# A change to a kernel

A Trainium2 kernel in raw Bass. Each change is traced through the code before it is run; then its result is given, and at the end why.

## The inputs

From the reference program:

~~~python
D_MODEL = 1024
BATCH = 1
SEQ = 512
DEPTH = 1
FOX_HEADS = 4
FOX_HEAD_DIM = D_MODEL // 16
RET_HEADS = 4
RET_HEAD_DIM = D_MODEL // 16
GDN_HEADS = 4
GDN_HEAD_DIM = D_MODEL // 8
FOX_WIDTH = FOX_HEADS * FOX_HEAD_DIM
RET_WIDTH = RET_HEADS * RET_HEAD_DIM
GDN_WIDTH = GDN_HEADS * GDN_HEAD_DIM
D_MIX = FOX_WIDTH + RET_WIDTH + GDN_WIDTH
Q_BLOCK = 128
RET_CHUNK = 128
GDN_CHUNK = 64
CONV_WIDTH = 4
RET_ANGLE_BASE = 10000.0
N_GROUPS = 4
EXPERTS_PER_GROUP = 8
TOP_K_EXPERTS = 2
EXPERT_FF = D_MODEL // 4
NORM_EPS = 1e-6
IN_SPLITS = (FOX_WIDTH, FOX_WIDTH, FOX_WIDTH, FOX_HEADS,
             RET_WIDTH, RET_WIDTH, RET_WIDTH, RET_WIDTH,
             GDN_WIDTH, GDN_WIDTH, GDN_WIDTH, GDN_WIDTH, GDN_HEADS, GDN_HEADS)
D_IN = sum(IN_SPLITS)
kernel_name = "hybrid_fox_retnet_gdn_hmoe"
F32 = jnp.float32
~~~

The reference program's inputs, by name, type and shape:

~~~text
x: float32 [1, 512, 1024]
norm1_w: float32 [1, 1024]
w_in: float32 [1, 1024, 3852]
fox_forget_bias: float32 [1, 4]
gdn_conv_w: float32 [1, 4, 1536]
gdn_a_log: float32 [1, 4]
gdn_dt_bias: float32 [1, 4]
gdn_norm_w: float32 [1, 128]
w_out: float32 [1, 1024, 1024]
norm2_w: float32 [1, 1024]
router_group_w: float32 [1, 1024, 4]
router_group_b: float32 [1, 4]
router_expert_w: float32 [1, 1024, 32]
router_expert_b: float32 [1, 4, 8]
expert_w1: float32 [1, 4, 8, 1024, 256]
expert_w3: float32 [1, 4, 8, 1024, 256]
expert_w2: float32 [1, 4, 8, 256, 1024]
final_norm_w: float32 [1024]
~~~

## The kernel

This version passes the check below. Parts that the changes do not touch are left out, as marked.

~~~python
from contextlib import ExitStack
import math
import numpy as np
import concourse.bass as bass
from concourse import mybir
F32 = mybir.dt.float32
F32R = mybir.dt.float32r
BF16 = mybir.dt.bfloat16
I32 = mybir.dt.int32
U32 = mybir.dt.uint32
ACT = mybir.ActivationFunctionType
ALU = mybir.AluOpType
AX_X = mybir.AxisListType.X
P = 128
D = 1024
S = 512
T = S // P
KC = D // P
HK = KC // 2
NH = 4
HD = 64
GW = NH * P
# ... lines 23 to 30 left out
LEVELS = 6
HB = P // 2
FQ, FK, FV, FFG = 0, 256, 512, 768
RQ, RK, RV, RG = 772, 1028, 1284, 1540
GQ, GK, GV, GZ, GA, GB = 1796, 2308, 2820, 3332, 3844, 3848
WMAX = 260
GROUPS = [("n", "zb", GZ + 260, 260), ("n", "fv", FV, 260),
# ... lines 38 to 42 left out
NIN = len(GROUPS)
GR_IN = 2 * NIN
# ... lines 45 to 52 left out
PART_DONE, _at = {}, 0
for _g, (_n, _i, _parts, _, _, _, _kind) in enumerate(GRANULES):
    _at += _i < _parts - 1
    PART_DONE[_g] = _at if _i < _parts - 1 else ("y", _n, (T if _kind == "n" else 2) - 1)
AFTER = {g: [] for g in range(GR_IN)}
for _i in range(NIN):
    AFTER[2 * _i + 1].append(("evac", _i))
AFTER[3].append(("gates",))
AFTER[5].append(("gcum",))
AFTER[7][:0] = [("vt", 0), ("vt", 1)]
AFTER[9][:0] = [("vt", 2), ("vt", 3)]
AFTER[14].append(("ss", 0))
AFTER[15] += [("ssT", 0), ("dec", 0), ("dec", 1)]
AFTER[16] += [("ss", 1), ("kt", 0), ("kt", 1), ("ssT", 1), ("kt", 2), ("ktv", 0), ("ktv", 1), ("ktv", 2), ("decx", 0)]
AFTER[17] += [("kt", 3), ("ktv", 3), ("prep", 0), ("prep", 1)]
AFTER[18].append(("xt", 0))
for _i in range(LEVELS):
    AFTER[18 + _i].append(("lv", 0, _i))
AFTER[23] += [("dec", 2), ("dec", 3), ("decx", 2)]
AFTER[24] += [("fin", 0), ("prep", 2), ("prep", 3)]
AFTER[25].append(("xt", 1))
for _i in range(LEVELS - 1):
# ... lines 75 to 81 stand in the diff
OO = {0: 0, 2: 1, 4: 2, 6: 3}
RS = {0: (0, 0), 1: (0, 2), 3: (2, 0), 4: (2, 2)}
RO = {2: 0, 5: 1}
RT = {3: 0, 6: 1}
MT = [4, 5, 6, 7, 2, 3]
PW = [S - j * P for j in range(T)]
POFF = [sum(PW[:j]) for j in range(T)]
def tensor_orders():
    a, b = [("par",)], [("xT", t, i) for t in range(T) for i in range(2)]
    for g in range(GR_IN):
        if g % 2 == 0:
            kind = GROUPS[g // 2][0]
            a += [("y", g // 2, n) for n in range(T if kind == "n" else 2)]
        for task in AFTER[g]:
            if task[0] == "vt":
                b.append(task)
            elif task[0] == "gcum":
                b.append(task)
            elif task[0] in ("ss", "ssT"):
                b.append(task)
            elif task[0] == "kt":
                b.append(task)
            elif task[0] == "prep":
                b += [(n, task[1]) for n in ("bB", "KK", "QK")]
            elif task[0] == "xt":
                b += [("XT", 2 * task[1]), ("XT", 2 * task[1] + 1)]
            elif task[0] == "lv":
# ... lines 109 to 111 left out
                    b += [("UT", 2 * pr, lv), ("UT", 2 * pr + 1, lv)]
                b += [("Xp" if lv < LEVELS - 1 else "Up", 2 * pr + i, lv) for i in range(2)]
            elif task[0] == "fin":
                for t in (2 * task[1], 2 * task[1] + 1):
# ... lines 116 to 121 stand in the diff
            a += [("fT", k - 1, i) for i in range(2)]
        if k >= 2:
            a.append(("fO", k - 2))
        if k in WS:
            b.append(("wS", WS[k]))
        if k in OO:
            b.append(("o", OO[k]))
            if OO[k] < T - 1:
                b.append(("Sp", OO[k]))
# ... lines 131 to 133 left out
        if k in RO:
            b.append(("rO", RO[k]))
        if k in RT:
# ... lines 137 to 157 stand in the diff
for _name, _n in [("ident", P), ("eps", 1), ("eps128", 1), ("ones", P), ("iota", CAP), ("tok1", T), ("thr", 8),
                  ("desc", NE), ("gdesc", NG), ("rankm", P), ("tri", P), ("strict", P), ("negmask", P), ("nM1", HB), ("id64", HB),
                  ("cos", T * 32), ("sin", T * 32), ("nM", (LEVELS - 1) * HB), ("dm", NH * S)]:
    CONST[_name] = (_at, _n)
    _at += _n
NCONST = _at
# ... lines 164 to 206 left out
def build(nc, consts, x, n1w, w_in, foxb, convw, alog, dtb, gnw, w_out, n2w, rgw, rgb, rew, reb,
# ... lines 208 to 213 left out
    RM = R2 + 29 * KB
# ... lines 215 to 220 left out
    with ExitStack() as ctx:
        def at(name, shape, offset, dt=F32):
            return nc.alloc_sbuf_tensor_at(name, shape, dt, offset=BASE + offset)
        def sem(name):
            return ctx.enter_context(nc.semaphore(name))
# ... lines 226 to 258 left out
        mix = at("mix", [P, T, D], RM)
# ... lines 260 to 262 left out
        oret = at("oret", [P, T, 256], R7)
# ... lines 264 to 288 left out
        gB = [gb01[:, 0], gb01[:, 1]] + [mix[:, 2 * i:2 * i + 2, 0:256].rearrange("p a (b n) -> p a b n", b=2) for i in range(2)]
# ... lines 290 to 300 left out
        vb = at("vb", [P, T, NH, P], R3 + 16 * KB)
        kbg = at("kbg", [P, T, NH, P], R3 + 24 * KB)
# ... lines 303 to 310 left out
        ssn, rn, ssx4 = keep[:, 88:104], keep[:, 104:120], keep[:, 120:136]
# ... lines 312 to 325 left out
        full = [sem(f"full{i}") for i in range(8)]
        free = [sem(f"free{i}") for i in range(8)]
        s_const = sem("s_const"); s_const2 = sem("s_const2"); s_n1 = sem("s_n1"); s_cw = sem("s_cw"); s_par = sem("s_par")
        s_x = [sem(f"s_x{t}") for t in range(T)]
        raw_full = [sem(f"raw_full{i}") for i in range(3)]
        whi_done = sem("whi_done"); wlo_done = sem("wlo_done"); half_used = sem("half_used")
        ssx_done = sem("ssx_done"); xn_done = sem("xn_done"); hhi_done = sem("hhi_done")
        act_self = sem("act_self"); dve_self = sem("dve_self"); pool_self = sem("pool_self")
        tap0_done = sem("tap0_done"); silu_done = sem("silu_done")
        z_in = sem("z_in"); gexp_in = sem("gexp_in"); gexp_done = sem("gexp_done"); gates_done = sem("gates_done")
# ... lines 336 to 342 stand in the diff
        rot_done = sem("rot_done")
        sx_ready = sem("sx_ready"); pe_ready = sem("pe_ready"); pf_ready = sem("pf_ready"); foxh_done = sem("foxh_done"); gsq_read = sem("gsq_read"); scores_read = sem("scores_read")
        zg_done = sem("zg_done"); sqr_done = sem("sqr_done"); ssr_done = sem("ssr_done"); rtr_done = sem("rtr_done")
        mixr_done = sem("mixr_done"); mixg_done = sem("mixg_done"); rk_done = sem("rk_done"); silu2_done = sem("silu2_done"); s_x2 = sem("s_x2in")
        s_out = sem("s_out")
# ... lines 348 to 359 left out
        def wait_full(e, name):
            b, n = BANK[name]
            e.wait_ge(full[b], n + 1)
        def wait_read(e, name):
            b, n = BANK[name]
            e.wait_ge(free[b], n + 1)
        def release(ins, name):
            return ins.then_inc(free[BANK[name][0]], 1)
        tcol = {"v0": 8, "v1": 10, "k0": 4, "k1": 6, "q0": 0, "q1": 2}
        CONVN = {"v0": 0, "v1": 2, "k0": 4, "k1": 6, "q0": 8, "q1": 10}
# ... lines 370 to 428 left out
        s_rw = sem("s_rw"); ss2_done = sem("ss2_done"); s_h2d = sem("s_h2d")
        rf_done = sem("rf_done"); one_set = sem("one_set"); pass_done = sem("pass_done"); rw_ready = sem("rw_ready"); lg_used = sem("lg_used"); ssp_done = sem("ssp_done"); ssp_sum = sem("ssp_sum"); r2_done = sem("r2_done")
        rexp_in = sem("rexp_in"); rexp_done = sem("rexp_done")
        m_done = sem("m_done"); route_done = sem("route_done")
        slots_freed = sem("slots_freed")
        w1_full = [sem(f"w1_full{i}") for i in range(4)]
        w3_full = [sem(f"w3_full{i}") for i in range(4)]
        w2_full = [sem(f"w2_full{i}") for i in range(3)]
        sel_ready = sem("sel_ready"); idx_full = sem("idx_full"); idx_ready = sem("idx_ready"); gathered = [sem(f"gathered{i}") for i in range(3)]
        xt_full = sem("xt_full"); xt_ready = sem("xt_ready"); up_full = sem("up_full"); gate_full = sem("gate_full"); sa_ready = sem("sa_ready"); loop_self = sem("loop_self"); next_rank = sem("next_rank"); pool_step = sem("pool_step")
        hid_ready = sem("hid_ready"); ht_full = sem("ht_full"); ht_ready = sem("ht_ready")
        oyA = sem("oyA"); oyB = sem("oyB"); scattered = [sem(f"scattered{i}") for i in range(2)]; s_fn = sem("s_fn")
        s_y = [sem(f"s_y{t}") for t in range(T)]
        s_zero = sem("s_zero"); zero_set = sem("zero_set"); gw_ready = sem("gw_ready"); tok_ready = sem("tok_ready"); rows_half = sem("rows_half"); w3_half = sem("w3_half"); fn_full = sem("fn_full"); w1_half = sem("w1_half")
        selt_full = sem("selt_full"); last_full = sem("last_full"); yy_done = sem("yy_done")
        FNB = (1, 2)
        LAST = [(0, 3), (4, 7), (5, 6), (0, 3)]
        acc_done = sem("acc_done")
        ssf_done = sem("ssf_done"); fin_done = sem("fin_done")
# ... lines 448 to 464 left out
        def _(sp):
# ... lines 466 to 469 left out
            sp.dma_start(n1b[:, :], n1w[0:1, :].broadcast_to([P, D])).then_inc(s_n1, 16)
            tokens(1)
            def granule(g):
                if g >= 3:
                    sp.wait_ge(wlo_done, g - 2)
                _, _, _, chunks, c0, w, _ = GRANULES[g]
                src = w_in[0] if g < GR_IN else w_out[0]
                sp.dma_start(part(raw[g % 3], g),
                             src[chunks[0] * P:(chunks[-1] + 1) * P, c0:c0 + w].rearrange("(c p) n -> p c n", p=P)
                             ).then_inc(raw_full[g % 3], 16)
# ... lines 480 to 536 left out
            wait_full(sp, ("fO", NFOX - 1))
# ... lines 538 to 540 left out
            sp.wait_ge(mixg_done, NH)
# ... lines 542 to 548 left out
            wait_read(sp, ("mT", MT[-1]))
            load_w1(1)
            load_w3(1)
            for n in range(NOUT):
# ... lines 553 to 555 left out
                for t in range(T):
                    wait_read(sp, ("y", NIN + n, t))
# ... lines 558 to 613 left out
        def _(pe):
            order = {0: list(ORDER_A), 1: list(ORDER_B)}
            def begin(name):
                b, n = BANK[name]
                assert order[b // 4].pop(0) == name, name
                if n:
                    pe.wait_ge(free[b], n)
# ... lines 621 to 631 stand in the diff
                    ps = begin(name) if at == 0 else psum(name)
                    if g == 0:
                        wait_read(pe, ("xT", b, 0))
                        wait_read(pe, ("xT", b, 1))
                    for c, kc in enumerate(chunks):
                        if kind == "n":
                            tk = slice(b * P, (b + 1) * P)
                            o = ps[:, 0:w]
                            terms = ((hHi[:, kc, tk], hi[:, c, :]), (hHi[:, kc, tk], lo[:, c, :]),
                                     (hLo[:, kc, tk], hi[:, c, :]))
                        else:
                            ch = slice(b * P, (b + 1) * P)
                            o = ps[:, :]
                            terms = ((hi[:, c, ch], hHi[:, kc, :]), (hi[:, c, ch], hLo[:, kc, :]),
                                     (lo[:, c, ch], hHi[:, kc, :]))
                        for i, (l, r) in enumerate(terms):
                            m = pe.matmul(o, l, r, start=(at == 0 and c == 0 and i == 0),
# ... lines 649 to 655 stand in the diff
            def four(name, f):
                ps = begin(name)
                for h in range(NH):
# ... lines 659 to 661 left out
            def blocks(name, f, parts=(UP, DN)):
                ps = begin(name)
                for h in range(NH):
                    for r in parts:
# ... lines 666 to 669 left out
            def task(k):
# ... lines 671 to 728 left out
                elif k[0] == "fin":
                    for i in range(2):
                        t = 2 * k[1] + i
                        wait_read(pe, ("Up", t, LEVELS - 1))
                        pe.wait_ge(kt_done, NH)
                        four(("wT", t), lambda h, o: mm(o, kbg[:, t, h, :], Um[i][:, h, :]))
                        four(("u0", t), lambda h, o: mm(o, Um[i][:, h, :], vb[:, t, h, :]))
# ... lines 736 to 745 left out
            for g in range(GR_IN):
                granule(g, between=lambda b: turn_tokens(b + 2) if g == 0 and b + 2 < T else None)
                for k in AFTER[g]:
                    task(k)
            for i in range(4):
                src = rq if i < 2 else rk
# ... lines 752 to 758 stand in the diff
                    two = [begin(("fS", k, i)) for i in range(2)]
                    for i in range(2):
                        hp = slice(i * HD, (i + 1) * HD)
# ... lines 762 to 764 left out
                if k in WS:
                    n = WS[k]
                    wait_read(pe, ("Sp", n - 1))
                    four(("wS", n), lambda h, o: mm(o, kbg[:, n, h, :], St[:, h, :]))
                if k in OO:
# ... lines 770 to 772 left out
                    wait_read(pe, ("wS", n) if n else ("u0", 0))
# ... lines 774 to 810 left out
                if 1 <= k <= NFOX:
                    pr, t = FOX[k - 1]
# ... lines 813 to 819 left out
                if k >= 2:
                    pr, t = FOX[k - 2]
                    name = ("fO", k - 2)
# ... lines 823 to 825 left out
                    for j in range(t + 1):
                        for i in range(2):
                            h = 2 * pr + i
# ... lines 829 to 836 stand in the diff
                        pe.wait_ge(mixr_done, 1)
                    elif c >= 4:
                        pe.wait_ge(mixg_done, c - 3)
                    four(("mT", c), lambda t, o: pe.transpose(o, mix[:, t, c * P:(c + 1) * P], ident))
            for q, chunks in enumerate(QUARTERS):
# ... lines 842 to 850 stand in the diff
                    wait_read(pe, ("y", NIN + n, t))
                four(("hT", c), lambda t, o: pe.transpose(o, x2[:, t, c * P:(c + 1) * P], ident))
            def logits(n, i):
                c = out_chunks(n)[i]
                ps = begin(("lg",)) if c == 0 else psum(("lg",))
# ... lines 856 to 862 left out
            def turn_last(t):
                wait_read(pe, ("y", NIN + NOUT - 1, t))
# ... lines 865 to 1029 left out
        def _(act):
# ... lines 1031 to 1038 left out
            def squares(t):
# ... lines 1040 to 1043 left out
                act.activation(ssx[:, t:t + 1], ssx[:, t:t + 1], ACT.Sqrt, scale=1.0 / D, bias=eps).then_inc(ssx_done, 1)
# ... lines 1045 to 1062 left out
            def evac(n):
                kind, what, _, w = GROUPS[n]
# ... lines 1065 to 1118 left out
            def task(k):
                if k[0] == "evac":
                    evac(k[1])
                elif k[0] == "gates":
                    act.wait_ge(gexp_in, 1)
                    act.activation(e8, az, ACT.Exp, scale=-1.0)
                    act.activation(eb.rearrange("p (t n) -> p t n", t=T), GAB[:, :, 4:8], ACT.Exp, scale=-1.0)
                    act.activation(ea, PAL[:, :], ACT.Exp).then_inc(gexp_done, 1)
                elif k[0] == "gcum":
                    act.wait_ge(cum_done, 2)
                    act.activation(egc, cum[:, 0:16], ACT.Exp)
                    act.activation(egl, cum[:, 16:32], ACT.Exp)
                    act.activation(etl, tl, ACT.Exp).then_inc(cexp_done, 1)
                elif k[0] == "ssT" and k[1] == 1:
                    act.wait_ge(ss_read, 2)
                    act.activation(rks, ssk, ACT.Sqrt, bias=eps)
                    act.activation(rqs[:, :], ssq, ACT.Sqrt, scale=float(P), bias=const("eps128")).then_inc(root_done, 1)
                elif k[0] == "decx":
# ... lines 1137 to 1144 stand in the diff
                        wait_full(act, name)
                        release(act.activation(Xc[t % 2], vb4(name), ACT.Copy), name)
                elif k[0] == "silu":
                    act.wait_ge(z_in, 3)
                    act.activation(mix[:, :, 256:D], mix[:, :, 256:D], ACT.Silu).then_inc(silu2_done, 1)
                    act.activation(PDT[0:1, 0:1], eps[0:1, :], ACT.Exp)
                elif k[0] == "lv" and k[2]:
                    for i in range(2):
                        name = ("UT", 2 * k[1] + i, k[2])
                        wait_full(act, name)
                        if k[2] < LEVELS - 1:
                            release(act.activation(Uc[i], vb4(name), ACT.Copy), name)
                        else:
                            act.activation(Um[i][UP, :, UP], vb4(name, UP), ACT.Copy)
                            release(act.activation(Um[i][DN, :, DN], vb4(name, DN), ACT.Copy), name)
                elif k[0] == "fin":
                    for t in (2 * k[1], 2 * k[1] + 1):
                        for name, dst, sc in ((("wT", t), kbg, -1.0), (("u0", t), vb, 1.0)):
                            wait_full(act, name)
# ... lines 1164 to 1176 stand in the diff
            for i in range(4):
                name = ("rT", i)
                wait_full(act, name)
                release(act.activation((rqT if i < 2 else rkT)[:, i % 2, :], psum(name)[:, :], ACT.Copy), name)
            for k in range(KSTEPS):
                if k < NFOX:
                    pr, t = FOX[k]
                    w = (t + 1) * P
                    for i in range(2):
# ... lines 1186 to 1189 left out
                        act.activation(Pf[k % 2][i][:, 0:w], Sx[k % 2][i][:, 0:w], ACT.Exp, scale=HD ** -0.5,
                                       bias=nmx[:, u:u + 1], accum_out=rs[:, u:u + 1]).then_inc(pe_ready, 1)
                if k in OO:
# ... lines 1193 to 1195 left out
                    j = act.activation(kbg[:, n, :, :], psum(name)[:, :].rearrange("p (h n) -> p h n", h=NH), ACT.Copy)
                    release(j, name)
# ... lines 1198 to 1206 left out
                if 1 <= k <= NFOX:
                    pr, t = FOX[k - 1]
                    for i in range(2):
                        name = ("fT", k - 1, i)
                        wait_full(act, name)
                        if k >= 3:
                            wait_full(act, ("fO", k - 3))
# ... lines 1214 to 1225 left out
            act.activation(ssx4, ssx4, ACT.Sqrt, scale=1.0 / HD, bias=eps).then_inc(rtr_done, 1)
# ... lines 1227 to 1233 left out
            def squares_and_columns(n):
                for t in range(T):
                    wait_read(act, ("y", NIN + n, t))
# ... lines 1237 to 1257 left out
            act.activation(ss2, ss2, ACT.Sqrt, scale=1.0 / D, bias=eps).then_inc(ss2_done, 1)
            act.wait_ge(rexp_in, 1)
            act.activation(gd, gd, ACT.Exp).then_inc(rexp_done, 1)
            act.wait_ge(rexp_in, 2)
            act.activation(e2, mm1, ACT.Exp).then_inc(rexp_done, 1)
# ... lines 1263 to 1284 left out
            for t in range(T):
# ... lines 1286 to 1288 left out
                act.activation(ssf[:, t:t + 1], ssf[:, t:t + 1], ACT.Sqrt, scale=1.0 / D, bias=eps).then_inc(ssf_done, 1)
        @block.gpsimd
        def _(pool):
# ... lines 1292 to 1300 left out
            def bc(m):
                return m.unsqueeze(1).broadcast_to([P, NH, P])
            weight_low(0)
            weight_low(1)
            def task(k):
                if k[0] == "prep":
# ... lines 1307 to 1315 stand in the diff
                elif k == ("decx", 0):
                    masked(0)
                    masked(1)
                elif k == ("evac", GIDX["rv"]):
                    rotary(rq, 1)
                elif k == ("evac", GIDX["za"]):
                    rotary(rk, 2)
            def masked(t):
                i = t % 2
                pool.wait_ge(d_exp, t + 1)
                pool.tensor_tensor(Ym[i][:, :, :], Dm[i][:, :, :], bc(strict), ALU.mult).then_inc(ds_ready, 1)
                pool.tensor_tensor(Dm[i][:, :, :], Dm[i][:, :, :], bc(tri), ALU.mult).then_inc(di_ready, 1)
            def rotary(r, n):
# ... lines 1329 to 1331 left out
                co = cosT.unsqueeze(2).broadcast_to([P, T, NH, 32])
                si = sinT.unsqueeze(2).broadcast_to([P, T, NH, 32])
# ... lines 1334 to 1336 left out
                pool.tensor_tensor(rtmp[1][:, :, :, :], t2, si, ALU.mult)
                pool.tensor_tensor(rtmp[2][:, :, :, :], t1, si, ALU.mult)
                link(pool.tensor_tensor(rtmp[3][:, :, :, :], t2, co, ALU.mult))
# ... lines 1340 to 1345 stand in the diff
                    task(k)
                if ("decx", 0) in AFTER[g]:
                    weight_low(g + 2)
            pool.wait_ge(silu2_done, 1)
            for t in range(T):
                m4 = mix[:, t, GW:D].rearrange("p (h n) -> p h n", h=NH)
                j = pool.tensor_tensor(m4, m4, bc(PGN[:, :]), ALU.mult)
            j.then_inc(zg_done, 1)
# ... lines 1354 to 1362 stand in the diff
                    pool.wait_ge(s_rw, 48)
                    pool.tensor_tensor(rw[:, :, :], rw[:, :, :], n2p[:, :].unsqueeze(2).broadcast_to([P, KC, NG + NE]),
                                       ALU.mult).then_inc(rw_ready, 1)
# ... lines 1366 to 1368 left out
            def gather(U, s, ready=2):
                pool.wait_ge(idx_ready, U + ready)
# ... lines 1371 to 1397 left out
            for t in range(T):
                pool.wait_ge(s_y[t], 16)
                pool.tensor_tensor(yt[t][:, 0, :], yt[t][:, 0, :], yt[t][:, 1, :], ALU.add).then_inc(yy_done, 1)
        @block.vector
        def _(dve):
# ... lines 1403 to 1407 left out
            def v4(name):
                return psum(name)[:, :].rearrange("p (h n) -> p h n", h=NH)
# ... lines 1410 to 1438 left out
            def evac(n):
                kind, what, _, _ = GROUPS[n]
# ... lines 1441 to 1455 left out
            def gates():
# ... lines 1457 to 1485 left out
                dve.tensor_tensor(lfc[:, 12:16], lfc[:, 8:12], lf[:, 8:12], ALU.add).then_inc(gates_done, 1)
            def task(k):
# ... lines 1488 to 1491 left out
                elif k[0] == "gcum":
# ... lines 1493 to 1495 left out
                    dve.tensor_scalar(rowsF, psum(k)[0:16, 192:320], -float(HD ** 0.5), None, ALU.mult).then_inc(rows_done, 1)
# ... lines 1497 to 1540 left out
                elif k[0] == "dec":
# ... lines 1542 to 1546 left out
                    j.then_inc(d_raw, 1)
                elif k[0] == "prep":
                    t = k[1]
                    i = t % 2
                    dve.wait_ge(ds_ready, t + 1)
# ... lines 1552 to 1573 left out
                    dve.tensor_tensor(Uc[i], Yc[i], id64.unsqueeze(1).broadcast_to([P, NH, HB]), ALU.add).then_inc(uinit, 1)
                elif k[0] == "lv":
                    _, pr, lv = k
                    if lv < LEVELS - 1:
                        mask = nM[:, lv, :].unsqueeze(1).broadcast_to([P, NH, HB])
                        for op, out, in1 in (("Y", Yc, [mask, mask]), ("Xp", Xc, Xc)):
                            for i in range(2):
                                name = (op, 2 * pr + i, lv)
                                wait_full(dve, name)
                                release(dve.tensor_tensor(out[i], vb4(name), in1[i], ALU.mult if op == "Y" else ALU.add), name)
                    else:
                        for i in range(2):
                            name = ("Y", 2 * pr + i, lv)
                            wait_full(dve, name)
                            release(dve.tensor_scalar(Yc[i][DN, :, :], vb4(name, DN), -1.0, None, ALU.mult), name)
                        for i in range(2):
                            name = ("Up", 2 * pr + i, lv)
                            wait_full(dve, name)
                            release(dve.tensor_copy(Um[i][UP, :, DN], vb4(name, UP)), name)
# ... lines 1593 to 1599 stand in the diff
                    for i in range(2):
                        u = 2 * k + i
                        name = ("fS", k, i)
                        wait_full(dve, name)
# ... lines 1604 to 1607 left out
                            dve.wait_ge(pe_ready, u - 3)
                        j = dve.tensor_tensor_reduce(out=Sx[k % 2][i][:, 0:w], in0=psum(name)[:, 0:w], in1=cB8[:, 2 * pr + i, 0:w],
                                                     scale=1.0, scalar=-3.0e38, op0=ALU.add, op1=ALU.max,
                                                     accum_out=mx[:, u:u + 1])
# ... lines 1612 to 1623 stand in the diff
                    wait_full(dve, name)
                    if n == 0:
                        j = dve.tensor_copy(St[:, :, :], v4(name))
                    else:
                        for h in range(NH):
                            j = dve.scalar_tensor_tensor(out=St[:, h, :], in0=St[:, h, :],
                                                         scalar=egl[:, 4 * n + h:4 * n + h + 1],
                                                         in1=psum(name)[:, h * P:(h + 1) * P],
                                                         op0=ALU.mult, op1=ALU.add)
                    release(j, name)
                if k in RS:
                    n0, j0 = RS[k]
                    for jj in (j0, j0 + 1):
                        for n in (n0, n0 + 1):
# ... lines 1638 to 1641 left out
                            release(dve.tensor_tensor(retP[n % 2][:, POFF[jj]:POFF[jj] + PW[jj]], psum(name)[:, 0:PW[jj]],
# ... lines 1643 to 1646 left out
                if k in (2, 4, 6, 8):
                    t = k // 2 - 1
                    dve.wait_ge(sqr_done, t + 1)
                    j = dve.tensor_reduce(ssn[:, 4 * t:4 * t + 4], gsq[t][:, :, :], AX_X, ALU.add)
                    if t == T - 1:
                        j.then_inc(gsq_read, 1)
                if k < NFOX:
                    pr, t = FOX[k]
# ... lines 1655 to 1661 left out
                if k >= 2:
                    pr, t = FOX[k - 2]
                    name = ("fO", k - 2)
                    dve.wait_ge(foxh_done, k - 1)
                    tk = slice(t * P, (t + 1) * P)
                    release(dve.tensor_tensor(hLo[:, pr, tk], psum(name)[:, 0:P], hHi[:, pr, tk].bitcast(F32), ALU.subtract), name)
                if k == KSTEPS - 2:
                    dve.wait_ge(sqr_done, T + 1)
                    link(dve.tensor_reduce(ssx4.rearrange("p (t h) -> p t h", t=T),
# ... lines 1671 to 1690 stand in the diff
                release(dve.tensor_tensor(hLo[:, c, :], psum(name)[:, :], hHi[:, c, :].bitcast(F32), ALU.subtract), name)
# ... lines 1692 to 1709 stand in the diff
            dve.wait_ge(s_x2, 16 * T)
            for n in range(NOUT):
                for t in range(T):
                    name = ("y", NIN + n, t)
                    wait_full(dve, name)
                    xs = x2[:, t, OUTB[n][0]:sum(OUTB[n])]
                    release(dve.tensor_tensor(xs, psum(name)[:, 0:OUTB[n][1]], xs, ALU.add), name)
            wait_read(dve, ("y", NIN + NOUT - 1, T - 1))
# ... lines 1718 to 1720 left out
            release(dve.tensor_copy(x2T[:, KC - 1, 0:3 * P], psum(name)[:, 0:3 * P]), name)
            name = ("hTl",)
            wait_full(dve, name)
            release(dve.tensor_copy(x2T[:, KC - 2:, 3 * P:], psum(name)[:, 0:2 * P].rearrange("p (c n) -> p c n", n=P)), name)
            dve.wait_ge(ssp_done, 1)
            dve.tensor_reduce(ss2, ssp.rearrange("p (t n) -> p t n", t=T), AX_X, ALU.add).then_inc(ssp_sum, 1)
            dve.wait_ge(ss2_done, 1)
            dve.reciprocal(r2, ss2).then_inc(r2_done, 1)
            name = ("lg",)
# ... lines 1730 to 1744 left out
            dve.tensor_tensor(gd, gl, gm.unsqueeze(2).broadcast_to([P, T, NG]), ALU.subtract).then_inc(rexp_in, 1)
# ... lines 1746 to 1758 left out
            def token_columns():
# ... lines 1760 to 1764 left out
                dve.tensor_tensor(TG[:, :, :, 0], w4[:, :, 0, :], w4[:, :, 1, :], ALU.add).then_inc(tok_ready, 1)
# ... lines 1766 to 1788 left out
            def one_hots(U, q, rows=sel):
# ... lines 1790 to 1794 left out
                dve.tensor_tensor(rows[:, :, :, :], it, ev.broadcast_to([P, T, 2, CAP]), ALU.is_equal).then_inc(sel_ready, 1)
# ... lines 1796 to 1805 left out
            def turned(U):
                dve.wait_ge(xt_full, U + 2)
                dve.wait_ge(up_full, U + 1)
                dve.tensor_tensor(xT[:, 4:8, :], pb[2][:, :].rearrange("p (c n) -> p c n", n=P),
                                  n2p[:, 4:8].unsqueeze(2).broadcast_to([P, HK, P]), ALU.mult).then_inc(xt_ready, 1)
# ... lines 1811 to 1813 left out
            def unit(p, u):
# ... lines 1815 to 1834 left out
                for i, done in enumerate((oyA, oyB)):
                    cs = slice(i * 512, (i + 1) * 512)
                    dve.scalar_tensor_tensor(out=oy[o][:, cs], in0=xg[s][:, cs], scalar=slot[:, u, 2:3], in1=pb[5 + i][:, :],
                                             op0=ALU.mult, op1=ALU.add).then_inc(done, 1)
            def start(p):
# ... lines 1840 to 1852 left out
                else:
                    dve.tensor_scalar(rank, rank, -float(CAP), None, ALU.add).then_inc(next_rank, 1)
# ... lines 1855 to 1886 left out
def kernel(**inputs):
# ... lines 1888 to 1894 left out
    args = [nc.dram_tensor("const_dram", table.shape, _mybir.dt.from_np(table.dtype), kind="ExternalInput").ap()]
    for name in _INS:
# ... lines 1897 to 1901 left out
        args.append(nc.dram_tensor(f"in_{name}_dram", a.shape, _mybir.dt.from_np(a.dtype), kind="ExternalInput").ap())
    for i, (shape, dtype) in enumerate(_OUTS):
        dt = _mybir.dt.from_np(_np.dtype(dtype))
        args.append(nc.dram_tensor(f"out_{i}_dram", shape, dt, kind="ExternalOutput").ap())
# ... lines 1906 to 1908 left out
~~~

## The check

Each version is built for the chip and then run in the instruction-level simulator with its race detector on. The run must end, and the outputs must be finite and agree with the reference within bounds. A version can fail by a data race, a semaphore race, a deadlock, NaN or inf, wrong values, a read of memory that it has not written, or a refusal by the build. The simulator fills memory that was never written with NaN and refuses most reads of bytes that still belong to an earlier tile.

## Change 1, to the kernel above

~~~diff
--- before.py
+++ after.py
@@ -75,7 +75,8 @@
     AFTER[25 + _i].append(("lv", 1, _i))
 AFTER[26].append(("silu",))
 AFTER[29] += [("lv", 1, LEVELS - 1), ("fin", 1)]
-FOX = [(u // T, u % T) for u in range(NH // 2 * T)]
+TILES = (0, 1, 3, 2)
+FOX = [(0, t) for t in range(T)] + [(1, t) for t in TILES]
 NFOX = len(FOX)
 KSTEPS = NFOX + 2
 WS = {1: 1, 3: 2, 5: 3}
@@ -116,6 +117,8 @@
                     b += [("wT", t), ("u0", t)]
     b += [("rT", i) for i in range(4)]
     for k in range(KSTEPS):
+        if k >= NFOX:
+            a.append(("y", NIN, TILES[k - NFOX]))
         if k < NFOX:
             a += [("fS", k, i) for i in range(2)]
         if 1 <= k <= NFOX:
@@ -137,21 +140,23 @@
             b.append(("rB", RT[k]))
     b += [("mT", c) for c in MT]
     for n in range(NOUT):
-        a += [("y", NIN + n, t) for t in range(T)]
+        a += [("y", NIN + n, t) for t in (TILES[2:] if n == 0 else range(T))]
     b += [("hT", c) for c in range(4)] + [("lg",)] + [("hT", c) for c in range(4, KC)] + [("hTl",), ("rank",)]
     return a, b
 ORDER_A, ORDER_B = tensor_orders()
 BANK = {}
 for _base, _order in ((0, ORDER_A), (4, ORDER_B)):
-    _uses, _at, _held = [0] * 4, 0, None
+    _uses, _at, _held = [0] * 4, 0, set()
     for _name in _order:
-        if _at % 4 == _held:
+        while _at % 4 in _held:
             _at += 1
         _b = _at % 4
         BANK[_name] = (_base + _b, _uses[_b])
         _uses[_b] += 1
-        if _name == ("lg",):
-            _held = _b
+        if _name == ("lg",) or _name in [("y", NIN, t) for t in TILES[:2]]:
+            _held.add(_b)
+        if _name == ("y", NIN, TILES[-1]):
+            _held.clear()
         _at += 1
 CONST = {}
 _at = 0
@@ -336,7 +341,7 @@
         cum_done = sem("cum_done"); rows_done = sem("rows_done"); cexp_done = sem("cexp_done")
         vb_done = sem("vb_done"); s_bw = sem("s_bw"); s_cB = sem("s_cB"); s_gB = [sem(f"s_gB{t}") for t in range(T)]; xe_done = sem("xe_done")
         sq_done = sem("sq_done"); root_done = sem("root_done"); ss_read = sem("ss_read"); kt_done = sem("kt_done")
-        d_raw = sem("d_raw"); d_exp = sem("d_exp"); ds_ready = sem("ds_ready")
+        d_raw = sem("d_raw"); d_exp = sem("d_exp"); og_done = sem("og_done"); or_done = sem("or_done"); ds_ready = sem("ds_ready")
         di_ready = sem("di_ready"); qg_ready = sem("qg_ready")
         uinit = sem("uinit")
         y_copied = sem("y_copied")
@@ -621,11 +626,11 @@
                 return pb[b]
             def end(ins, name):
                 ins.then_inc(full[BANK[name][0]], 1)
-            def granule(g, ready=None, between=None):
+            def granule(g, ready=None, between=None, tiles=range(T)):
                 pe.wait_ge(wlo_done, g + 1)
                 n, at, parts, chunks, _, w, kind = GRANULES[g]
                 hi, lo = part(whi[g % 2], g), part(wlo[g % 2], g)
-                for b in range(T if kind == "n" else 2):
+                for b in tiles if kind == "n" else range(2):
                     name = ("y", n, b)
                     if ready is not None:
                         ready(b)
@@ -649,7 +654,7 @@
                                           stop=(at == parts - 1 and kc == chunks[-1] and i == 2), skip_group_check=True)
                     if at == parts - 1:
                         end(m, name)
-                    if at < parts - 1 and b == (T if kind == "n" else 2) - 1:
+                    if at < parts - 1 and b == (tiles[-1] if kind == "n" else 1):
                         m.then_inc(half_used, 1)
                     if between is not None:
                         between(b)
@@ -752,7 +757,7 @@
                 pe.wait_ge(rot_done, 1 if i < 2 else 2)
                 four(("rT", i), lambda t, o: pe.transpose(o, src[:, t, (i % 2) * P:(i % 2 + 1) * P], ident))
             pe.wait_ge(y_copied, 6)
-            for k in range(KSTEPS):
+            def step(k):
                 if k < NFOX:
                     pr, t = FOX[k]
                     w = (t + 1) * P
@@ -829,8 +834,13 @@
                             m = pe.matmul(ps[i * HD:(i + 1) * HD, 0:P], fv[:, j, h * HD:(h + 1) * HD], PT[(k - 2) % 2][i][:, j, :],
                                           start=(j == 0), stop=(j == t), skip_group_check=True)
                     end(m, name)
+            for k in range(NFOX):
+                step(k)
             def attention_tile(b):
-                wait_read(pe, ("fO", T + b))
+                at = TILES.index(b)
+                if 1 <= at <= 2:
+                    step(NFOX - 1 + at)
+                wait_read(pe, ("fO", T + at))
             def turn_mixed(q):
                 for c in QUARTERS[q]:
                     if c == 2:
@@ -842,9 +852,9 @@
                 if q:
                     for c in chunks:
                         wait_read(pe, ("mT", c))
-                after = {0: 2, 1: 1, 2: 1}.get(q)
+                after = {0: TILES[2], 1: 1, 2: 1}.get(q)
                 granule(GR_IN + q, attention_tile if q == 0 else None,
-                        lambda b: turn_mixed(q + 1) if b == after else None)
+                        lambda b: turn_mixed(q + 1) if b == after else None, TILES if q == 0 else range(T))
             def turn_x2(n, i):
                 c = out_chunks(n)[i]
                 for t in range(T):
@@ -1137,8 +1147,8 @@
                     for t in (k[1], k[1] + 1):
                         act.wait_ge(d_raw, t + 1)
                         act.activation(Dm[t % 2][:, :, :], Dm[t % 2][:, :, :], ACT.Exp).then_inc(d_exp, 1)
-                    for t in (k[1], k[1] + 1):
-                        act.activation(gB[t], gB[t], ACT.Exp).then_inc(xe_done, 1)
+                    if k[1] == 0:
+                        decay_rows(0)
                 elif k[0] == "xt":
                     for t in (2 * k[1], 2 * k[1] + 1):
                         name = ("XT", t)
@@ -1164,13 +1174,19 @@
                             j = act.activation(dst[:, t, :, :], psum(name)[:, :].rearrange("p (h n) -> p h n", h=NH),
                                                ACT.Copy, scale=sc)
                             release(j, name)
+            def decay_rows(t0):
+                for t in (t0, t0 + 1):
+                    act.activation(gB[t], gB[t], ACT.Exp).then_inc(xe_done, 1)
             for g in range(GR_IN):
                 plain = g % 2 and GROUPS[g // 2][1] not in CONVN
-                if not plain and (g % 2 or g < 2 or GROUPS[g // 2 - 1][1] not in CONVN):
+                behind = [k for k in AFTER[g] if k[0] == "xt" or k == ("fin", 0)]
+                if not plain and not behind and (g % 2 or g < 2 or GROUPS[g // 2 - 1][1] not in CONVN):
                     weight_high(act, g + 2)
                 for k in AFTER[g]:
                     task(k)
-                    if plain and k[0] == "evac":
+                    if k == ("fin", 0):
+                        decay_rows(2)
+                    if k in behind or plain and k[0] == "evac" and not behind:
                         weight_high(act, g + 2)
                 if g == 16:
                     weight_high(act, 18)
@@ -1307,9 +1323,6 @@
                     t = k[1]
                     i = t % 2
                     tk = slice(t * P, (t + 1) * P)
-                    if t >= 2:
-                        wait_read(pool, ("Up", t - 2, LEVELS - 1))
-                        masked(t)
                     wait_full(pool, ("QK", t))
                     pool.wait_ge(xe_done, t + 1)
                     pool.tensor_tensor(two(qT[:, :, tk]), two(qT[:, :, tk]), gB[t], ALU.mult).then_inc(qg_ready, 1)
@@ -1340,6 +1353,10 @@
                 pool.tensor_tensor(t1, rtmp[0][:, :, :, :], rtmp[1][:, :, :, :], ALU.subtract)
                 pool.tensor_tensor(t2, rtmp[2][:, :, :, :], rtmp[3][:, :, :, :], ALU.add).then_inc(rot_done, 1)
             for g in range(GR_IN):
+                if ("fin", 0) in AFTER[g]:
+                    for t in (2, 3):
+                        wait_read(pool, ("Up", t - 2, LEVELS - 1))
+                        masked(t)
                 if ("decx", 0) not in AFTER[g]:
                     weight_low(g + 2)
                 for k in AFTER[g]:
@@ -1354,9 +1371,14 @@
             for t in range(T):
                 wait_read(pool, ("o", t))
                 pool.tensor_tensor(gsq[t][:, :, :], kbg[:, t, :, :], kbg[:, t, :, :], ALU.mult).then_inc(sqr_done, 1)
+                if t == 0:
+                    pool.wait_ge(zg_done, 1)
+                m4 = mix[:, t, GW:D].rearrange("p (h n) -> p h n", h=NH)
+                pool.tensor_tensor(m4, m4, kbg[:, t, :, :], ALU.mult).then_inc(og_done, 1)
             for pr in range(NH // 2):
                 wait_read(pool, ("rB", pr))
             pool.tensor_tensor(osq[:, :, :], oret[:, :, :], oret[:, :, :], ALU.mult).then_inc(sqr_done, 1)
+            pool.tensor_tensor(mix[:, :, 256:GW], mix[:, :, 256:GW], oret[:, :, :], ALU.mult).then_inc(or_done, 1)
             for g in range(GR_IN, GR - 2):
                 weight_low(g + 2)
                 if g == GR_IN + 2:
@@ -1593,7 +1615,14 @@
             for g in range(GR_IN):
                 for k in AFTER[g]:
                     task(k)
+            def state_sum(n):
+                name = ("wS", n)
+                wait_full(dve, name)
+                wait_read(dve, ("u0", n))
+                release(dve.tensor_tensor(vb[:, n, :, :], v4(name), vb[:, n, :, :], ALU.add), name)
             for k in range(KSTEPS):
+                if k == min(WS):
+                    state_sum(WS[k])
                 if k < NFOX:
                     pr, t = FOX[k]
                     w = (t + 1) * P
@@ -1612,12 +1641,8 @@
                         release(j, name)
                         dve.wait_ge(free[BANK[name][0]], BANK[name][1] + 1)
                         dve.tensor_scalar(nmx[:, u:u + 1], mx[:, u:u + 1], -float(HD ** -0.5), None, ALU.mult).then_inc(sx_ready, 1)
-                if k in WS:
-                    n = WS[k]
-                    name = ("wS", n)
-                    wait_full(dve, name)
-                    wait_read(dve, ("u0", n))
-                    release(dve.tensor_tensor(vb[:, n, :, :], v4(name), vb[:, n, :, :], ALU.add), name)
+                if k in WS and k > min(WS):
+                    state_sum(WS[k])
                 if k in OO and OO[k] < T - 1:
                     n = OO[k]
                     name = ("Sp", n)
@@ -1671,20 +1696,14 @@
                                            osq[:, :, :].rearrange("p t (h n) -> p t h n", h=NH), AX_X, ALU.add))
                     link(dve.tensor_tensor(rn, rqs[:, :], rqs[:, :], ALU.mult))
                     dve.tensor_tensor(ssn, ssn, rn, ALU.mult).then_inc(ssr_done, 2)
-            def gate_step(h):
-                for t in range(T):
-                    m = mix[:, t, GW + h * P:GW + (h + 1) * P]
-                    j = dve.scalar_tensor_tensor(out=m, in0=kbg[:, t, h, :], scalar=rn[:, 4 * t + h:4 * t + h + 1],
-                                                 in1=m, op0=ALU.mult, op1=ALU.mult)
-                j.then_inc(mixg_done, 1)
+            def gate_step(i):
+                m = mix[:, :, GW + i * 2 * P:GW + (i + 1) * 2 * P].rearrange("p t (h n) -> p t h n", h=2)
+                norm = rn.rearrange("p (t h) -> p t h", t=T)[:, :, 2 * i:2 * i + 2]
+                dve.tensor_tensor(m, m, norm.unsqueeze(3).broadcast_to([P, T, 2, P]), ALU.mult).then_inc(mixg_done, 2)
             def retention_step():
-                for t in range(T):
-                    for h in range(NH):
-                        m = mix[:, t, 256 + h * HD:256 + (h + 1) * HD]
-                        j = dve.scalar_tensor_tensor(out=m, in0=oret[:, t, h * HD:(h + 1) * HD],
-                                                     scalar=ssx4[:, 4 * t + h:4 * t + h + 1],
-                                                     in1=m, op0=ALU.mult, op1=ALU.mult)
-                j.then_inc(mixr_done, 1)
+                m = mix[:, :, 256:GW].rearrange("p t (h n) -> p t h n", h=NH)
+                norm = ssx4.rearrange("p (t h) -> p t h", t=T)
+                dve.tensor_tensor(m, m, norm.unsqueeze(3).broadcast_to([P, T, NH, HD]), ALU.mult).then_inc(mixr_done, 1)
             def low_part(c):
                 name = ("mT", c)
                 dve.wait_ge(hhi_done, 2 * T + MT.index(c) + 1)
@@ -1692,18 +1711,16 @@
             dve.wait_ge(rtr_done, 1)
             link(dve.reciprocal(rn, ssn))
             link(dve.tensor_tensor(rn, rn, rqs[:, :], ALU.mult))
-            dve.wait_ge(zg_done, 1)
-            for h in range(3):
-                gate_step(h)
-            low_part(4)
-            low_part(5)
-            gate_step(3)
+            dve.wait_ge(og_done, T)
+            for i in range(2):
+                gate_step(i)
             dve.wait_ge(mixg_done, NH)
             dve.sem_inc(slots_freed, 1)
             dve.wait_ge(rtr_done, 2)
             link(dve.reciprocal(ssx4, ssx4))
+            dve.wait_ge(or_done, 1)
             retention_step()
-            for c in MT[2:]:
+            for c in MT:
                 low_part(c)
             dve.tensor_copy(rankb[:, :], const("rankm"))
             dve.tensor_copy(onesb[:, :], ones)
~~~

### Trace

1. The diff, hunk by hunk.
- `FOX`: second pair order becomes tiles 0,1,3,2 (`TILES`).
- `tensor_orders`: `("y", NIN, TILES[0])` and `TILES[1]` enter ORDER_A at k=8 and 9; the first output group lists only tiles 3,2 afterwards.
- `BANK`: `_held` becomes a set, holding the banks of y0 and y1 until y2 is placed.
- New semaphores `og_done`, `or_done`.
- `granule`: a `tiles` order; `half_used` fires on `tiles[-1]`.
- PE: the step loop becomes `step(k)`; 0..7 run first, 8 and 9 inside `attention_tile`; `turn_mixed(1)` follows tile 3.
- ACT: `decay_rows(2)` moves behind ("fin",0); `weight_high` moves behind xt and fin 0.
- Pool: `masked(2)`, `masked(3)` move to the start of g=24; the products with `kbg` and `oret` move here from DVE.
- DVE: `state_sum(1)` goes ahead of the k=1 maximum; `gate_step` covers two heads, with increments of 2; `retention_step` is one instruction; all `low_part` calls come last.

2. PE order against ORDER_A; `begin` asserts the pop order. List: k=8 gives y0, fT(7,0), fT(7,1), fO6; k=9 gives y1, fO7; then y3, y2. Execution of the first output granule: tile 0 has at=0, no step, waits fO4, begins y0. Tile 1 has at=1, runs `step(8)` (fT7 pair, fO6), waits fO5, begins y1. Tile 3 has at=2, runs `step(9)` (fO7), waits fO6, begins y3. Tile 2 waits fO7 and begins y2. The sequences agree.

3. Does each tile wait for its own attention result? FOX[4+at] = (1, TILES[at]), so `wait_read(pe, ("fO", T + at))` names (1,b): tile 3 is index 6 and tile 2 index 7. DVE releases fO only after `foxh_done`, so both hHi and hLo are written. The first pair was read earlier in DVE order.

4. Banks. Let y0 take residue r. The fT pair and fO6 take r+1, r+2, r+3; the next position is r, held, so y1 takes r+1. fO7 takes r+2, y3 takes r+3; r and r+1 are skipped, so y2 takes r+2. The four open accumulations sit on four banks, and fT7, fO6, fO7 never enter a held one. y2 follows fO7, whose release is awaited. No other group's start flag can clear the bits of y0 or y1, the zero-region hazard that the Trainium skill describes under PSUM.
After `clear()` the position advances to r+3, so later output groups may be rotated over banks relative to before. Named waits go through `BANK`. The DVE releases the first group in t order without needing the second, so `begin` on a rotated bank only stalls. Later literal uses such as `pb[2]` have mostly left-out waits; no printed line shows one depending on the old rotation.

5. Is there a cycle, since steps 8 and 9 now lie behind `pe.wait_ge(wlo_done, g + 1)` for g=30? (AFTER reaches 29, and with fifteen input groups GR_IN is 30.) Pool does `weight_low(30)` and `(31)` at g=28, 29, before its `sqr_done` loop. SP waits for fO7 at a printed line whose preceding granule calls are left out. However, DVE at k=2 waits `sqr_done` 1, which Pool reaches only after both `weight_low` calls. The old kernel could therefore reach fO7 only if SP had already loaded both granules. No cycle is added.

6. Weight slots: q=0 ends on tile 2 = `tiles[-1]`, where `half_used` fires once; the other quarters end on 3. On the last quarter tiles run 0..3, so `("y", n, T-1)` in PART_DONE is still last. `range(T)[-1]` is 3. The counts hold.

7. ACT weight calls: could one be doubled? `g == 16: weight_high(act, 18)` fits the convolution groups ending at group 7. At g=18 the old guard called once; now `behind` is [xt 0], the guard skips, and the call follows xt 0. g=24 has fin 0: once. g=25 is plain with xt 1; the evac call is suppressed by `not behind`: once. Each number still appears once.

8. Do those moves deadlock? At g=24 ACT waits wT/u0 of tiles 0,1 from PE, behind granule 24, whose weights were made at g=22. Pool at g=24 first waits Up(0) and Up(1), produced at g=23, and `d_exp` 3, 4, given by ("decx",2) at g=23. Then `weight_low(26)` waits for ACT after fin 0. Fin 0 on PE needs Up reads and `kt_done`, not Pool's g=24 work. At g=25, xt 1 needs the DVE prep of tiles 2,3, fed by the early `masked`. Closed.

9. `masked(3)` before `prep(2)`: it writes Ym[1], Dm[1], guarded by Up(1); tile 2 uses index 0. `ds_ready` still rises in tile order. `decay_rows(2)` follows the `d_raw` waits of decx 2 on ACT, and Pool's product still waits `xe_done` t+1. gB[2], gB[3] lie in mix columns 0:256; silu and the new products use 256 and up. `decay_rows` is defined before the loop that calls it.

10. `state_sum(1)` at k=1: DVE waits wS1 before reading fS1. PE issues fS1 and then wS1, which needs Sp0, read by DVE at k=0. The two fS(1) banks follow input y tiles and the two fS(0) banks, so they need no DVE work of k=1. `u0` 1 was released by ACT. No cycle.

11. New Pool products. m4 was scaled by Pool's own earlier loop; the Trainium skill says consecutive Pool instructions are no barrier between Q7 cores, and here Pool awaits `zg_done`, raised by the last instruction of that loop, before the first product. The product with oret follows the `rB` waits that already guard the osq read of oret; mix 256:512 is ordered by `silu2_done`. All operands are SBUF fp32, legal for Pool.

12. DVE: `og_done` 4 precedes `gate_step`; `or_done` precedes retention. Shapes: m is [P,4,2,128], norm [P,4,2] broadcast to 128; column 4t+h picks heads 2i, 2i+1. Retention is [P,4,4,64]. `link` precedes each reader of rn and ssx4. `mixg_done` runs 2, 4: PE's 1 and 2 (chunks 4,5) are met by heads 0,1, and 3 and 4 (chunks 6,7) by the second. Three factors are multiplied in another order, a rounding change only.

13. `slots_freed` now precedes `low_part(4)` and `(5)`. Is something freed too soon? DVE has consumed fO7 at k=9, so PE has finished with Pf/PT; kbg reads ended before `og_done` 4; `sqr_done` 5 covers the rB reads. oret is still being read, but its old DVE reader also came after this increment. Closed as far as printed.

14. `low_part` now sits behind `rtr_done` 2 and `or_done`. PE at q=1 waits the mT4/5 reads. ACT's second `rtr_done` is issued after its steps, and its ssx4 input is made by DVE at k=8. Pool's `or_done` comes before its `weight_low(32)`. The q=0 granule needs only `mixg_done` 2, so none of these needs mT4 read. No cycle.

15. Weighing: no fault follows from the printed lines. The riskiest new access is the y0/y1 accumulation left open while fT7, fO6 and fO7 use neighbouring banks; `while _at % 4 in _held` closes it. What remains is the left-out uses of literal banks and freed slots. The forecast is a pass.

Verdict before the run: it passes the check (chance of passing: 83 in 100).

### Result

The version passed the check. It also gave the right result on a Trainium2 chip.

## Why change 1 passed

A near version deadlocked:

~~~text
DeadlockException: Deadlock detected!
simulate(): machine quiescent with 32 timeline(s) still parked — deadlock:
  core 0 I-2955: parked on SemWait { wait: SyncWait { sync_type: semaphore, id: 109, ant_name: Some("free1"), wait_mode: sem_ge_imm, wait_value: Some(21), wait_reg: None }, receive_overhead_ns: 29 }
  core 0 I-302: parked on SemWait { wait: SyncWait { sync_type: semaphore, id: 102, ant_name: Some("full2"), wait_mode: sem_ge_imm, wait_value: Some(22), wait_reg: None }, receive_overhead_ns: 0 }
[cut]
~~~

From that version to this one:

~~~diff
--- before.py
+++ after.py
@@ -147,13 +147,15 @@
 BANK = {}
 for _base, _order in ((0, ORDER_A), (4, ORDER_B)):
-    _uses, _at, _held = [0] * 4, 0, None
+    _uses, _at, _held = [0] * 4, 0, set()
     for _name in _order:
-        if _at % 4 == _held:
+        while _at % 4 in _held:
             _at += 1
         _b = _at % 4
         BANK[_name] = (_base + _b, _uses[_b])
         _uses[_b] += 1
-        if _name == ("lg",):
-            _held = _b
+        if _name == ("lg",) or _name in [("y", NIN, t) for t in TILES[:2]]:
+            _held.add(_b)
+        if _name == ("y", NIN, TILES[-1]):
+            _held.clear()
         _at += 1
 CONST = {}
~~~

The riskiest place is the bank map for output tiles opened early. `("y", NIN, 0)` and `("y", NIN, 1)` receive terms from every quarter, and `end` fires only at `at == parts - 1`, so their banks cannot be read until the last quarter. Between them stand fT(7,0), fT(7,1) and fO6.

The near version held no bank for them. Four positions later, y1 takes y0's bank. `begin` then issues `pe.wait_ge(free[b], n)` for y0's release, which needs later matmuls on that same PE queue: a cycle of one engine with itself.

The message fits. If y0 is use 20 of bank 1, y1 is use 21 and waits `free1` for 21. fO7, behind y1, is then use 21 of bank 2, so its reader waits `full2` for 22. The message gives no tile names, and the group list is left out, so the pairing is likely rather than certain.

`_held.add(_b)` with `while _at % 4 in _held` puts y0, y1, y3, y2 on four banks and keeps fT7, fO6 and fO7 off the held ones. `_held.clear()` comes only after y2, the last tile opened. The rule comes from the code.

The trace in hindsight. The forecast was right. Step 4 decided it: residues r, r+1, r+3 and r+2 for y0, y1, y3 and y2 recount correctly, and fO7 at r+2 is read before y2 begins there. Step 4 gave the bit-clearing hazard as what the hold avoids; the near run stopped earlier, at the wait in `begin`. Step 7 rests on the left-out group order, and steps 5 and 13 partly on left-out SP code and buffer addresses. The pass settles, for the simulator, the doubts about rotated literal banks and early `slots_freed`; the chip run gave the right result.

To carry over. When an accumulation group is opened early among short-lived PSUM uses, recount the bank rotation: no later `begin` on that queue may land on its bank before the group's own last matmul has been issued.
